# A change to a kernel

A Trainium2 kernel in raw Bass. Each change is traced through the code before it is run; then its result is given, and at the end why.

## The inputs

From the reference program:

~~~python
D_MODEL = 1024
BATCH = 1
SEQ = 512
DEPTH = 2
D_FF = 4 * D_MODEL
NORM_EPS = 1e-6
N_EVEN = (DEPTH + 1) // 2
N_ODD = DEPTH // 2
GDN_HEADS = 8
GDN_HEAD_DIM = 64
GDN_WIDTH = GDN_HEADS * GDN_HEAD_DIM
GDN_CONV = 4
GDN_CHUNK = 64
SC_WIDTH = D_MODEL - GDN_WIDTH
SC_CONV = 3
EVEN_IN = 4 * GDN_WIDTH + 2 * GDN_HEADS + 3 * SC_WIDTH
NSA_HEADS = 16
NSA_HEAD_DIM = D_MODEL // NSA_HEADS
NSA_KV_GROUPS = 4
NSA_HPG = NSA_HEADS // NSA_KV_GROUPS
NSA_KV_WIDTH = NSA_KV_GROUPS * NSA_HEAD_DIM
CMP_BLOCK = 32
CMP_STRIDE = 16
CMP_HIDDEN = 256
SEL_BLOCK = 64
N_SELECT = 16
WINDOW = 512
Q_BLOCK = 128
ODD_IN = NSA_HEADS * NSA_HEAD_DIM + 6 * NSA_KV_WIDTH + 3 * NSA_HEADS
ROPE_THETA = 500000.0
ROPE_DIM = NSA_HEAD_DIM // 4
N_HEADS = D_MODEL // 128
QK_NOPE_DIM = 64
QK_ROPE_DIM = 32
QK_HEAD_DIM = QK_NOPE_DIM + QK_ROPE_DIM
V_HEAD_DIM = 64
ATTN_WIDTH = N_HEADS * V_HEAD_DIM
Q_LORA_RANK = D_MODEL // 4
KV_LORA_RANK = D_MODEL // 4
ROPE_THETA_2 = 10000.0
N_BRANCHES = 2
def setup_inputs(seed=0):
    out = dict(first_inputs(seed))
    for name, value in second_inputs(seed + 1).items():
        if name != "x":
            out[name + "_2"] = value
    return out
def setup_inputs(seed=0):
    import zlib
    import numpy as np
    out = dict(_drawn_inputs(seed))
    spreads = {}
    factors = {'mix_norm': 4.146,
     'mlp_norm': 5.125,
     'final_norm': 5.281,
     'ev_o_norm': 8.0,
     'od_cmp_pos': 3.553,
     'norm_g_2': 4.035,
     'q_latent_g_2': 8.0,
     'kv_latent_g_2': 8.0,
     'w_uq_2': 3.502,
     'q_head_g_2': 8.0,
     'k_head_g_2': 8.0,
     'b_merge_2': 7.545}
    for name, (base, spread) in spreads.items():
        noise = np.random.default_rng([zlib.crc32(name.encode()), seed]).standard_normal(out[name].shape)
        drawn = base * np.exp(spread * noise) if base else spread * noise
        out[name] = jnp.asarray(drawn.astype(out[name].dtype))
    for name, factor in factors.items():
        out[name] = (out[name] * factor).astype(out[name].dtype)
    return out
~~~

## The kernel

This version passes the check below. Parts that the changes do not touch are left out, as marked.

~~~python
import numpy as np
from concourse import mybir
F32 = mybir.dt.float32
F32R = mybir.dt.float32r
BF16 = mybir.dt.bfloat16
ACT = mybir.ActivationFunctionType
ALU = mybir.AluOpType
AX = mybir.AxisListType.X
P = 128
T = 512
D = 1024
KT = D // P
NT = T // P
FF_PARTS = 8
RING = 3
# ... lines 16 to 41 left out
def columns(widths):
    at, out = 0, {}
    for name, width in widths:
        out[name] = (at, width)
        at += width
# ... lines 47 to 59 left out
AB_ROWS = 40
def rope_rows(theta, rot, base, width):
# ... lines 62 to 66 left out
    for r0 in range(base, P, width):
# ... lines 68 to 97 left out
def stream_of(inp):
# ... lines 99 to 126 left out
    ab = np.zeros((D, AB_ROWS), w.dtype)
    ab[:, 0:GDN_H], ab[:, 32:32 + GDN_H] = w[:, 2048:2056], w[:, 2056:2064]
    blocks.append(pad(np.concatenate([ab[k:k + P] for k in range(0, D, P)], 1), TILES * P))
# ... lines 130 to 162 left out
    for l in range(LAYERS2):
        w = inp["w_in_2"][l]
        cq, ckv, kpe, za, uf, zf, ga, gf = np.split(w, np.cumsum([256, 256, 32, 512, 512, 512, 1024]), axis=1)
# ... lines 166 to 282 left out
def plan_core():
    block, bank, split, beside, early = {}, {}, {}, {}, set()
# ... lines 285 to 296 left out
    def gemm(keys, blocks, pool=0, apart=False):
        nonlocal at
        if apart:
            early.update(keys[:-1])
        for key in keys:
            block[key] = (at, at + blocks - 1)
            use(key, pool)
        at += blocks
    def scratch(*key):
        use(key, 1)
    def splits(*keys):
        for key in keys:
            split[key] = len(split)
# ... lines 310 to 315 left out
    def each(name, *rest, n):
        for m in range(n):
            gemm([(name, *rest, m)], 1)
# ... lines 319 to 381 left out
    gemm([("ab",)], 1)
    for t, tile in enumerate(GDN_TILES):
        gemm([tile], 1)
# ... lines 385 to 393 left out
    for m in range(0, KT, 2):
        gemm([("outb", m), ("outb", m + 1)], 1, apart=True)
# ... lines 396 to 406 left out
    for m in range(0, KT, 2):
        gemm([("out", 0, m), ("out", 0, m + 1)], 1, apart=True)
# ... lines 409 to 413 left out
    gemm([("gl_gates",)], 1)
# ... lines 415 to 417 left out
    for key, half in NSA_FRONT:
# ... lines 419 to 421 left out
        else:
            gemm([key], 1)
    scratch("rcol")
    scratch("gateT")
    gemm([("ks", 1)], 1)
# ... lines 427 to 429 left out
    gemm([("v", tt) for tt in range(NT)], 4)
# ... lines 431 to 445 left out
    for l in range(LAYERS2):
# ... lines 447 to 449 left out
        gemm([("kpe", l, 0)], 1, pool=1)
        each("uf", l, n=4)
        for which in (1, 0):
            scratch("lat", l, which)
        splits(*[("cn", l, i) for i in LATENTS])
        gemm([("kn", l, i) for i in range(4)], 1, apart=True)
        gemm([("uq", l, n) for n in range(4)], 1, apart=True)
        gemm([("uq", l, n) for n in range(4, 6)], 1, apart=True)
        turn[0] += 2
        gemm([("v2", l, tt) for tt in range(NT)], 1, apart=True)
# ... lines 460 to 485 left out
    return block, bank, split, beside, early, at, sums
class Core:
    pass
def place(nc, c):
# ... lines 490 to 507 left out
    c.w_hi, at = put("w_hi", [P, RING, TILES * P], at, F32R)
    c.w_lo, at = put("w_lo", [P, RING, TILES * P], at, F32R)
# ... lines 510 to 532 left out
    c.h_hi, _ = put("h_hi", [P, KT, T], h, F32R)
    c.h_lo, _ = put("h_lo", [P, KT, T], h + 16384, F32R)
# ... lines 535 to 618 left out
    c.q_hi, _ = put("q_hi", [P, 4, T], a + 16384, F32R)
    odd = [put(f"u_odd_{i}", [P, 2, T // 2], o + 2048 * i)[0] for i in range(2)]
    o += 4096
    c.head_t, _ = put("head_t", [P, 2, T], a + 16384)
    far, o = put("prob2_far", [P, 2, T], o)
    near = [put(f"prob2_{i}", [P, 2, T], at_rstd + 4096 * i)[0] for i in range(2)]
    c.prob2 = [*near, far]
    c.u_odd = [odd[g // 2][:, g % 2, :] for g in range(FG)]
    c.k_pe_hi, o = put("k_pe_hi", [P, T], o, F32R)
    c.probT2, _ = put("probT2", [P, 2, 2, T], a + 8192)
    c.kpe, _ = put("kpe", [P, T], a + 8192 + 4096)
    c.k_root, _ = put("k_root", [P, 4, T], a)
    c.kn = [far[:, 0, :], far[:, 1, :], c.probT2[:, 0, 0, :], c.probT2[:, 0, 1, :]]
    assert o <= tail, o - tail
    place_gates(c, put, local, at_rstd, a)
    c.u_f, _ = put("u_f", [P, 4, T], a + 16384 + 8192)
def place_gates(c, put, local, at_rstd, a):
    far = local + 57344
    c.t2_hi, _ = put("t2_hi", [P, PAIRS, 4, HALF], local, F32R)
    low, o = put("t2_lo", [P, 3, 4, HALF], local + 40960, F32R)
    low_far, _ = put("t2_lo_far", [P, 1, 4, HALF], far, F32R)
    c.t2_lo = [low[:, i] for i in range(3)] + [low_far[:, 0]]
    c.w_hi_g, o = put("w_hi_g", [P, 2, 4 * SUM_BLOCK], local + 16384 + 512 - 4 * PAIR_SHIFT, F32R)
    c.w_lo_g, o = put("w_lo_g", [P, 2, 4 * SUM_BLOCK], o, F32R)
    o = (o + 63) // 64 * 64
    c.part_g, o = put("part_g", [P, 3, HALF], o)
    c.first_g, o = put("first_g", [P, 2, HALF], o)
    last, o = put("gated_last", [P, T], o)
    assert o <= local + 40960
    at = [at_rstd, at_rstd + 2048, local + 53248, local + 55296, at_rstd + 4096, at_rstd + 6144, far + 4096]
    c.gated = [put(f"gated_{m}", [P, T], offset)[0][:, :] for m, offset in enumerate(at)] + [last[:, :]]
    pairs = [(at[0], at[1]), (at[2], at[3]), (local, local + 4096), (local + 2048, local + 6144)]
    c.m_hi, c.m_lo = [[t[:, k, :] for k in range(4)] + [put(f"{name}_{k}", [P, T], offsets[part], F32R)[0][:, :]
                                                       for k, offsets in enumerate(pairs, 4)]
                      for part, (name, t) in enumerate((("m_hi", c.a_hi), ("m_lo", c.a_lo)))]
def sum_slots(c, i):
    return (c.w_hi_s, c.w_lo_s) if i < UP_SUMS else (c.w_hi_g, c.w_lo_g)
def add_semaphores(nc, ctx, c):
    def sem(name):
        return ctx.enter_context(nc.semaphore(name))
    c.raw_loaded = [sem(f"raw_loaded_{i}") for i in range(RING)]
# ... lines 660 to 665 stand in the diff
    c.phase0_loaded = sem("phase0_loaded")
    c.phase1_loaded = sem("phase1_loaded")
    c.phase2_loaded = sem("phase2_loaded")
    c.out_written = sem("out_written")
    c.w_hi_ready = sem("w_hi_ready")
    c.w_lo_ready = sem("w_lo_ready")
    c.block_used = sem("block_used")
    c.w21_ready = sem("w21_ready")
    c.weight_sums = sem("weight_sums")
    c.s_hi_ready = sem("s_hi_ready")
    c.s_lo_ready = sem("s_lo_ready")
    c.gained = sem("gained")
    c.t_ready = sem("t_ready")
    c.first_ready = sem("first_ready")
    c.relu_ready = sem("relu_ready")
    c.split_src = sem("split_src")
    c.merged = sem("merged")
    c.split_hi = sem("split_hi")
    c.split_lo = sem("split_lo")
    c.vector_step = sem("vector_step")
    c.scalar_step = sem("scalar_step")
    c.sq_ready = sem("sq_ready")
    c.sq_used = sem("sq_used")
    c.sq_lo_ready = sem("sq_lo_ready")
    c.masks_rounded = sem("masks_rounded")
    c.total_ready = sem("total_ready")
    c.total_hi_ready = sem("total_hi_ready")
    c.norm_sq = sem("norm_sq")
    c.norm_sum = sem("norm_sum")
    c.norm_ready = sem("norm_ready")
    c.rstd_ready = sem("rstd_ready")
    c.final_ready = sem("final_ready")
    c.gain_ready = sem("gain_ready")
    c.conv_ready = sem("conv_ready")
    c.silu_done = sem("silu_done")
    c.gate_ready = sem("gate_ready")
    c.sig_ready = sem("sig_ready")
    c.g_e_ready = sem("g_e_ready")
    c.g_ln_ready = sem("g_ln_ready")
    c.g_ready = sem("g_ready")
    c.egt_ready = sem("egt_ready")
# ... lines 707 to 763 left out
def program_tensor(pe, nc, c, block, bank, split, beside, early, sum_blocks):
    mm = nc.tensor.matmul
    ident, ones = c.common[:, 0:P], c.ones_r[:, :].bitcast(F32)
    sums = [0]
    def claim(key):
        b, n, _ = bank[key]
        if n:
            pe.wait_ge(c.bank_read[b], n)
        return c.psum[b]
# ... lines 773 to 784 left out
    def three(out, w_hi, w_lo, x_hi, x_lo, first, last, shared=False):
        mm(out, w_hi, x_lo, start=first, stop=False, skip_group_check=shared)
        mm(out, w_lo, x_hi, start=False, stop=False, skip_group_check=shared)
        return mm(out, w_hi, x_hi, start=False, stop=last, skip_group_check=shared)
    def gemm(key, x_hi, x_lo, tile0=0, needs=None, cols=T, view=None, beside=None, width=P):
        out = claim(key)[0:width, 0:cols]
        if view:
            out = view(out)
        for k in range(len(x_hi)):
            b, t = block[key][0] + (tile0 + k) // TILES, (tile0 + k) % TILES
            if k == 0 or t == 0:
                pe.wait_ge(c.w_lo_ready, b + 1)
            if needs:
                needs(k)
            w = slice(t * width, t * width + width)
            ins = three(out, c.w_hi[:, b % RING, w], c.w_lo[:, b % RING, w], x_hi[k], x_lo[k],
                        k == 0, k == len(x_hi) - 1)
            if t == TILES - 1:
                ins.then_inc(c.block_used, 1)
            elif key in early and k == len(x_hi) - 1:
                ins.then_inc(fill(key), 1)
            if beside:
                beside(k)
    def token_major(keys, x_hi, x_lo, n_in, needs=None, beside=None):
        outs = [claim(key) for key in keys]
        first, last = block[keys[0]]
        for k in range(n_in):
            b, half = first + k // 2, k % 2
            if half == 0:
                pe.wait_ge(c.w_lo_ready, b + 1)
            if needs:
                needs(k)
            w = slice(half * T, half * T + T)
            for tt in range(NT):
                t = slice(tt * P, tt * P + P)
                ins = three(outs[tt][:, :], x_hi[:, k, t], x_lo[:, k, t], c.w_hi[:, b % RING, w], c.w_lo[:, b % RING, w],
                            k == 0, k == n_in - 1)
            if half:
                ins.then_inc(c.block_used, 1)
# ... lines 824 to 826 left out
    def sum_rounded(key, over, n=1):
        out = claim(key)
# ... lines 829 to 835 left out
    def sum_squares(key, over, n=1, rows=P):
        out = claim(key)
# ... lines 838 to 842 left out
    def norm_sum(n):
        i = NORMS.index(n)
        out = claim(("ssq", n))
# ... lines 846 to 853 left out
    def parted(*key, first=0):
        return lambda k: pe.wait_ge(c.split_lo, split[(*key, first + k)] + 1)
    h_hi, h_lo = tiles(c.h_hi), tiles(c.h_lo)
    a_hi, a_lo = tiles(c.a_hi), tiles(c.a_lo)
    def seven(key, half, t_hi, t_lo, w_sums, free=None, ready=None):
        b = block[key][0] + half
        i_sum = sum_blocks.index(b)
        pe.wait_ge(c.w_lo_ready, b + 1)
        pe.wait_ge(c.s_lo_ready, i_sum + 1)
        for n, (_, w, x) in enumerate(SEVEN):
# ... lines 864 to 870 left out
            for k in range(2):
                i = 2 * half + k
                if ready and x < X_11:
                    pe.wait_ge(c.split_lo, split[(*ready, i)] + 1)
                if w < 4:
                    start = w * SUM_BLOCK + k * P - (PAIR_SHIFT if half or w != W_11 else 0)
                    cols = slice(start, start + P)
                    w_hi, w_lo = c.w_hi[:, b % RING, cols], c.w_lo[:, b % RING, cols]
                else:
                    cols = slice((w - 4) * SUM_BLOCK + k * P, (w - 4) * SUM_BLOCK + k * P + P)
                    w_hi, w_lo = w_sums[0][:, i_sum % 2, cols], w_sums[1][:, i_sum % 2, cols]
                if x < X_11:
                    x_hi, x_lo = t_hi[i][:, x, :], t_lo[i][:, x, :]
                else:
                    row, t = 2 * i + (x > X_11), slice(HALF if x == X_22 else 0, T if x == X_22 else HALF)
                    x_hi, x_lo = c.h_hi[:, row, t], c.h_lo[:, row, t]
                mm(out, w_hi, x_lo, start=half == k == n % 2 == 0, stop=False, skip_group_check=True)
                mm(out, w_lo, x_hi, start=False, stop=False, skip_group_check=True)
                ins = mm(out, w_hi, x_hi, start=False, stop=half == k == 1, skip_group_check=True)
            if n == len(SEVEN) - 1:
                ins.then_inc(c.block_used, 1)
            elif half and n % 2:
                ins.then_inc(c.bank_filled[bnk], 1)
    def up_pair(layer, part, g):
        first = (part, g) == UP_PAIRS[0]
        def free(bnk):
            if first:
                pe.wait_ge(c.split_lo, split[("a", layer, int(bnk < 2), bnk)] + 1)
            elif bnk % 2 == 0:
                before = ("a", layer, part, bnk // 2) if g else ("a", layer, part - 1, 2 + bnk // 2)
                pe.wait_ge(c.split_lo, split[before] + 1)
        for half in range(2):
            seven(("up", layer, part, g), half, [c.t_hi[:, i] for i in range(PAIRS)], [c.t_lo[:, i] for i in range(PAIRS)],
                  (c.w_hi_s, c.w_lo_s), free, ("t", 2 * layer + 1) if first else None)
    def down(layer, part, g):
        if g == 0:
            pe.wait_ge(c.split_lo, split[("a", layer, part, NT - 1)] + 1)
        x_hi, x_lo = [tiles(t, NT, part % 2 * NT) for t in (c.a_hi, c.a_lo)]
        for m in range(NT * g, NT * g + NT):
            gemm(("down", layer, part, m), x_hi, x_lo, tile0=m % 2 * NT)
    def mlp(layer):
        n = 2 * layer + 1
        for part, m in FIRST_TILES[:NT]:
            gemm(("tile", layer, part, m), h_hi, h_lo, needs=parted("h", n) if m == 0 else None)
            if m == 0:
                norm_sum(n)
        for part in range(1, FF_PARTS + 1):
            for g in range(2):
                if (part, g) < UP_PAIRS[0]:
                    for m in range(2):
                        pe.wait_ge(c.split_lo, split[("a", layer, 0, m)] + 1)
                        gemm(("tile", layer, part, m), h_hi, h_lo)
# ... lines 923 to 929 stand in the diff
    low, high = pair
    AT = [(c.AT0, c.AT1)[h // 4][:, h % 4, :] for h in range(GDN_H)]
    def gates(key):
        out = claim(key)
        if key[0] == "gT":
            pe.wait_ge(c.g_ready, 1)
            for ch in range(NT):
                ins = nc.tensor.transpose(out[:, AB_ROWS * ch:AB_ROWS * ch + AB_ROWS], c.ab_row[0:AB_ROWS, chunks[ch]],
                                          ident[0:AB_ROWS, 0:AB_ROWS])
        elif key[0] == "gc":
            read(("gT",))
            ins = mm(out[:, 0:32], k0["triu"], c.tok[:, 0, :], start=True, stop=True)
        elif key[0] == "gl":
            read(("gc",))
            ins = mm(out[:, 0:32], ident[:, P - 1:P].to_broadcast([P, P]), c.tok[:, 2, :], start=True, stop=True)
        elif key[0] == "gcr":
            for ch in range(NT):
                ins = nc.tensor.transpose(out[0:8, chunks[ch]], c.tok[:, 2, 8 * ch:8 * ch + 8], ident)
        ins.then_inc(fill(key), 1)
    def grams(name, p):
        keys = [(name, 2 * p + s) for s in range(2)]
        outs = [claim(key) for key in keys]
        read(("l2", 4 + p))
        if name == "qk":
            read(("l2", p))
        for t in chunks:
            for s, r in enumerate(pair):
                ins = mm(outs[s][:, t], c.qkv[r, 4 + p, t], c.qkv[r, p if name == "qk" else 4 + p, t], start=True, stop=True)
                if t is chunks[-1]:
                    ins.then_inc(fill(keys[s]), 1)
    def turned(key, i):
        out = claim(key)
        if key[0] == "vt":
            read(("qkv", i))
        for t in chunks:
            ins = nc.tensor.transpose(out[:, t], c.qkv[:, i, t], ident)
        ins.then_inc(fill(key), 1)
    blocks_of = [(s, ch, 4 * s + ch) for ch in range(NT) for s in range(2)]
    def inverse_64(p):
        keys = [("y5", p, a) for a in range(2)]
        outs = [claim(key) for key in keys]
# ... lines 971 to 980 left out
    def inverse_64_out(p):
        keys = [("d5", p, a) for a in range(2)]
        outs = [claim(key) for key in keys]
# ... lines 984 to 994 left out
    def inverse_128(p):
        out = claim(("y6", p))
# ... lines 997 to 1000 left out
    def inverse_128_out(p):
        out = claim(("d6", p))
# ... lines 1003 to 1008 left out
    def solved_values(p):
        out = claim(("u", p))
# ... lines 1011 to 1015 left out
    def solved_keys(p):
        out = claim(("w", p))
# ... lines 1018 to 1048 left out
    for t, tile in enumerate(GDN_TILES):
        gemm(tile, h_hi, h_lo, beside=beside_tile(t))
# ... lines 1051 to 1056 left out
    def short_half(m):
        gemm(("outb", m), a_hi[4:8], a_lo[4:8], tile0=4 * (m % 2), needs=parted("yb") if m == 0 else None)
# ... lines 1059 to 1066 left out
    def step_state(ch):
        out = claim(("ds", ch))
# ... lines 1069 to 1078 left out
    claim(("o", 0))
# ... lines 1080 to 1082 left out
    for ch in range(1, NT):
# ... lines 1084 to 1087 left out
        out = claim(("ws", ch))
# ... lines 1089 to 1091 left out
        out = claim(("o", ch))
# ... lines 1093 to 1106 left out
    def solved(k):
        pe.wait_ge(c.split_lo, split[("ya", NT - 1)] + 1)
    for m in range(KT):
        gemm(("out", 0, m), a_hi[0:4], a_lo[0:4], tile0=4 * (m % 2), needs=solved if m == 0 else None)
    mlp(0)
    gemm(("gl_gates",), h_hi, h_lo, needs=parted("h", 2))
    norm_sum(2)
    def block_hidden(key, half):
        n, kv, b = 5 * N_CMP, key[1], block[key][half]
        out = c.psum[bank[key][0]] if half else claim(key)
        both = out[:, 0:2 * n].rearrange("p (b g c) -> p b g c", b=2, g=5)
        if not half:
            parted("kc", kv)(1)
        pe.wait_ge(c.w_lo_ready, b + 1)
        for t in range(TILES):
            w, at = slice(t * P, t * P + P), t * KC_RUN + half
            mm(both, c.w_hi[:, b % RING, w], c.kc[:, :, kv, :, at:at + N_CMP], start=half == t == 0, stop=half == 1 and t == TILES - 1,
               skip_group_check=True)
            ins = mm(both[:, 0], c.w_lo[:, b % RING, w], c.kc[:, 0, kv, :, at:at + N_CMP], start=False,
                     stop=half == 1 and t == TILES - 1, skip_group_check=True)
        ins.then_inc(c.block_used, 1)
    for name in ("kc", "vc"):
        for i in range(2):
            gemm((name, i), h_hi, h_lo)
    for key, half in NSA_FRONT:
        if key[0] == "cmp1":
            block_hidden(key, half)
        else:
            gemm(key, h_hi, h_lo)
    out = claim(("rcol",))
    pe.wait_ge(c.norm_ready, NORMS.index(2) + 1)
    for tt in range(NT):
        ins = mm(out[:, tt:tt + 1], c.norm[0:1, NORMS.index(2) % 2, tt * P:tt * P + P], ones[0:1, 0:1], start=True, stop=True)
    ins.then_inc(fill(("rcol",)), 1)
    out = claim(("gateT",))
    pe.wait_ge(c.gate_ready, 1)
    for tt in range(NT):
        ins = nc.tensor.transpose(out[:, 48 * tt:48 * tt + 48], c.gate_row[0:48, tt * P:tt * P + P], ident[0:48, 0:48])
    ins.then_inc(fill(("gateT",)), 1)
    pa = {n: c.params[:, a:a + w] for n, (a, w) in PARAMS.items()}
    out = claim(("kcb",))
# ... lines 1148 to 1150 left out
        ins = mm(out[:, 0:P], pa["cmp_k_w2"][:, k * P:k * P + P], c.hid_k[:, k, :], start=k == 0, stop=k == 1)
    ins.then_inc(fill(("kcb",)), 1)
    gemm(("ks", 1), h_hi, h_lo)
    out = claim(("vcb",))
# ... lines 1155 to 1161 left out
    def block_scores(qt):
        out = claim(("sc", qt))
# ... lines 1164 to 1171 left out
    for qt in range(NT):
        block_scores(qt)
        if qt < 2:
            gemm(("kw", qt), h_hi, h_lo)
    def beside_values(k):
        for name, i in BESIDE_V[k]:
            out = claim(("pcT", i))
# ... lines 1179 to 1182 left out
    token_major([("v", tt) for tt in range(NT)], c.h_hi, c.h_lo, KT, beside=beside_values)
# ... lines 1184 to 1186 left out
    def block_values(j):
        outs[j] = claim(("o1", j))
# ... lines 1189 to 1239 left out
    for m in range(KT):
        gemm(("out", 1, m), a_hi, a_lo, needs=(lambda k: read(("o1", k))) if m == 0 else None)
    mlp(1)
    k2 = {n: c.phase2[:, a:a + w] for n, (a, w) in PHASE2.items()}
    for l in range(LAYERS2):
        for name, n in (("ckv", 2), ("cq", 2), ("kpe", 1), ("uf", 4)):
            for i in range(n):
                gemm((name, l, i), h_hi, h_lo, needs=parted("h", 4 + l) if name == "ckv" and i == 0 else None)
# ... lines 1248 to 1251 left out
                if name == "uf" and i < 2:
                    at, out = sums[0], claim(("lat", l, 1 - i))
# ... lines 1254 to 1257 left out
        out = claim(("hs2", l, "rope"))
# ... lines 1259 to 1262 left out
        for i in range(4):
            gemm(("kn", l, i), cn_hi[2:4], cn_lo[2:4], tile0=2 * i, needs=parted("cn", l, first=2) if i == 0 else None)
        if l == 0:
            pe.wait_ge(c.phase2_loaded, 16)
        for h in range(6):
            gemm(("uq", l, h), cn_hi[0:2], cn_lo[0:2], tile0=2 * h if h < 4 else 2 * h - 4, needs=parted("cn", l) if h == 0 else None)
# ... lines 1269 to 1271 left out
        def query_sums(first, last):
            if not q_sums:
                q_sums.append(claim(("hs2", l, "q"))[:, 0:NT * MLA_H].rearrange("p (n h) -> p n h", n=NT))
# ... lines 1275 to 1284 left out
        pe.wait_ge(c.w_lo_ready, b + 1)
        for tt in range(NT):
            out, t = claim(("v2", l, tt)), slice(tt * P, tt * P + P)
            for k in range(2):
                w = slice(k * T, k * T + T)
                ins = three(out[:, :], c.cn_hi[:, 2 + k, t], c.cn_lo[:, 2 + k, t], c.w_hi[:, b % RING, w], c.w_lo[:, b % RING, w],
                            k == 0, k == 1)
            ins.then_inc(fill(("v2", l, tt)) if tt < NT - 1 else c.block_used, 1)
# ... lines 1293 to 1322 left out
        def values(n):
            j, qt = MLA_ITEMS[n]
            if qt == 0:
                outs[j] = claim(("o2", l, j))
# ... lines 1327 to 1342 left out
        for z in range(8):
            gemm((("za", "zf")[z // 4], l, z % 4), h_hi, h_lo, beside=lambda k: first_items(z, k))
# ... lines 1345 to 1355 left out
                values(2 * q - 2)
        pe.wait_ge(c.u_even_ready, (FG + 1) * (l + 1))
        for g in range(FG):
            for k in range(FK):
                key, t = ("dd", l, g, k), slice(k * P, k * P + P)
                out = claim(key)
                if g == k == 0:
                    mm(out[:, HALF:HALF + 2 * FG], k2["dft_d"][:, 0:P], c.u_ends, start=True, stop=True)
                mm(out[:, 0:P], c.u_f[:, g, 1 + k * P:1 + k * P + P], k2["dft_d"][:, 0:P], start=True, stop=True)
                mm(out[:, P:2 * P], c.u_odd[g][:, t], k2["dft_d"][:, P:2 * P], start=True, stop=True).then_inc(fill(key), 1)
        outs = [claim(("f", l, g)) for g in range(FG)]
        b = block[("f", l, 0)][0]
        pe.wait_ge(c.w_lo_ready, b + 1)
        for g in range(FG):
            for k in range(FK):
                read(("dd", l, g, k))
                for part in range(2):
                    t, w, d = [slice(at, at + n) for at, n in ((part * HALF, HALF), (k * T + part * HALF, HALF), (part * P, P))]
                    ins = three(outs[g][:, t], c.d_hi[:, k, g, d], c.d_lo[:, k, g, d], c.w_hi[:, b % RING, w], c.w_lo[:, b % RING, w],
                                k == part == 0, k == FK - 1, shared=True)
                if k == FK - 1:
                    ins.then_inc(fill(("f", l, g)) if g < FG - 1 else c.block_used, 1)
        def merged(branch, p):
            for m in (2 * p, 2 * p + 1):
                def needs(k):
                    if p == 0:
                        pe.wait_ge((c.oa_lo, c.rows_lo)[branch], 4 * l + k + 1)
                    elif branch and k == 0:
                        pe.wait_ge(c.split_lo, split[("m", l, m - 2)] + 1)
                gemm(("y", l, branch, m), a_hi[4 * branch:4 * branch + 4], a_lo[4 * branch:4 * branch + 4], tile0=4 * (m % 2), needs=needs)
        for p in range(PLAIN_GATES):
            for m in (2 * p, 2 * p + 1):
                gemm(("ga", l, m), h_hi, h_lo)
            merged(0, p)
        for n, (branch, p) in enumerate(GATE_PAIRS):
            for half in range(2):
                seven(("gate", l, branch, p), half, [c.t2_hi[:, i] for i in range(PAIRS)], c.t2_lo, (c.w_hi_g, c.w_lo_g),
                      ready=None if n else ("t2", l))
            merged(branch, p)
        for m in range(KT):
# ... lines 1396 to 1402 stand in the diff
        return
    key = {1: ("out", 0, k), 2: ("down", 0, FF_PARTS - 1, k), 3: ("out", 1, k), "final": ("down", 1, FF_PARTS - 1, k),
           5: ("out2", 0, k)}[n]
    b, use, _ = bank[key]
    eng.wait_ge(c.bank_read[b], use + 1)
def norm_gain(c, pa, n, k):
    if n == "final":
        return c.tiny[:, 24 + k:25 + k]
    name, first = {0: ("mix_norm", 0), 1: ("mlp_norm", 0), 2: ("mix_norm", KT), 3: ("mlp_norm", KT), 5: ("norm2", KT)}[n]
    return pa[name][:, first + k:first + k + 1]
def by_phase(row):
    return row.rearrange("p (h c) -> p h c", h=8)
def block_positions(pa):
    return pa["cmp_pos"].rearrange("p (c h) -> p h c", c=2)
def source_numbers(split):
    return {key: n for n, key in enumerate(k for k in split if k[0] == "cn")}
def program_scalar(act, nc, c, block, bank, split, beside, early, n_blocks, sums, squares_behind):
    f = nc.scalar.activation
    source = source_numbers(split)
    pa = {n: c.params[:, a:a + w] for n, (a, w) in PARAMS.items()}
    eps = pa["eps"]
    count = {"w": 0, "w21": 0, "s_hi": 0, "sq": 0, "used": 0, "rstd": 0, "step": 0, "norm_sq": 0}
    reader = [None, None]
    def weights(upto):
        while count["w"] <= min(upto, n_blocks - 1):
            b = count["w"]
            act.wait_ge(c.raw_loaded[b % RING], 16 * (b // RING + 1))
            if b >= RING:
                act.wait_ge(c.block_used, b - RING + 1)
            n = TILES * (P if b else AB_ROWS)
            if b in sums:
                w21(b)
                sums_hi(b)
            cols = slice(0, n)
            if b in sums:
                end = 4 * SUM_BLOCK if sums.index(b) % 2 else 3 * SUM_BLOCK
                cols, to = slice(SUM_BLOCK, end), slice(SUM_BLOCK - PAIR_SHIFT, end - PAIR_SHIFT)
                ins = f(c.w_hi[:, b % RING, to], c.raw[:, b % RING, cols], ACT.Copy)
                cols = slice(end, n)
            if cols.start < n:
                ins = f(c.w_hi[:, b % RING, cols], c.raw[:, b % RING, cols], ACT.Copy)
            ins.then_inc(c.w_hi_ready, 1)
            count["w"] += 1
    def w21(b):
# ... lines 1447 to 1456 left out
        elif i >= UP_SUMS and (i - UP_SUMS) % (2 * len(GATE_PAIRS)) == 0:
            act.wait_ge(c.split_lo, split[("t2", (i - UP_SUMS) // (2 * len(GATE_PAIRS)), PAIRS - 1)] + 1)
        f(c.psum[SUM_BANKS[0]][:, 0:SUM_BLOCK], c.raw[:, b % RING, 0:SUM_BLOCK], ACT.Copy).then_inc(c.w21_ready, 1)
    def sums_hi(b):
# ... lines 1461 to 1465 left out
        if i > 1:
            act.wait_ge(c.block_used, sums[i - 2] + 1)
        f(sum_slots(c, i)[0][:, i % 2, :], c.pairs[SUM_BANKS[0] // 2][:, :, :].rearrange("p b t -> p (b t)"), ACT.Copy).then_inc(c.s_hi_ready, 1)
    def product(key):
# ... lines 1470 to 1472 left out
        act.wait_ge(c.block_used, block[key][1] + 1)
# ... lines 1474 to 1502 left out
    def log_mean(dst, key, width, n=1, rows=P):
        count["used"] += n
        act.wait_ge(c.sq_used, count["used"])
        f(dst, c.psum[bank[key][0]][0:rows, :], ACT.Ln, bias=eps[0:rows, :], scale=1.0 / width).then_inc(release(key), 1)
    def rstds(keys, width, n=1):
        outs = [c.rstd[:, (count["rstd"] + i) % 2, :] for i in range(len(keys))]
        for key, out in zip(keys, outs):
            log_mean(out, key, width, n)
# ... lines 1511 to 1514 left out
    def hi(key, dst, after=None):
# ... lines 1516 to 1519 left out
        f(dst, c.stage[:, split[key] % 3, :], ACT.Copy).then_inc(c.split_hi, 1)
# ... lines 1521 to 1538 left out
    def norm_hi(n, k):
        f(c.h_hi[:, k, :], c.x[:, k, :], ACT.Copy, scale=norm_gain(c, pa, n, k)).then_inc(c.split_hi, 1)
# ... lines 1541 to 1560 left out
    def mlp(layer):
        norm_n = 2 * layer + 1
        tile, first_pair = [block[("tile", layer, *key)][0] for key in FIRST_TILES], block[("up", layer, *UP_PAIRS[0])][0]
        def gained(i):
            if i:
                act.wait_ge(c.split_lo, split[("t", norm_n, i - 1)] + 1)
# ... lines 1567 to 1570 left out
        def input_sums_hi(i):
            act.wait_ge(c.t_ready, layer * PAIRS + i + 1)
            f(c.t_hi[:, i, :, :].rearrange("p b t -> p (b t)"),
              c.pairs[INPUT_BANKS[0] // 2][:, :, :].rearrange("p b t -> p (b t)"), ACT.Copy).then_inc(c.split_hi, 1)
        def squared(part, m, b):
# ... lines 1576 to 1578 left out
            f(y[:, :], y[:, :], ACT.Square).then_inc(c.split_hi, 1)
# ... lines 1580 to 1587 left out
        gained(2)
        squared(0, 0, 0)
        squared(0, 1, 1)
        input_sums_hi(2)
        weights(tile[5])
        gained(3)
        squared(0, 2, 2)
        input_sums_hi(3)
        weights(tile[5] + 1)
        squared(0, 3, 3)
        w21(first_pair)
        weights(tile[5] + 2)
        sums_hi(first_pair)
        squared(1, 0, 0)
        w21(first_pair + 1)
        weights(first_pair)
        squared(1, 1, 1)
        sums_hi(first_pair + 1)
        weights(first_pair + 1)
        for n, (part, g) in enumerate(UP_PAIRS):
            key, down = ("up", layer, part, g), block[("down", layer, part - 1, NT * g)][0]
            ahead = block[("up", layer, *UP_PAIRS[n + 1])][0] if n + 1 < len(UP_PAIRS) else None
            weights(down)
            if ahead:
                w21(ahead)
            weights(down + 1)
            if ahead:
                sums_hi(ahead)
            f(c.first[:, n % 2, :], filled((*key, 0))[:, 0:HALF], ACT.Copy).then_inc(c.first_ready, 1)
            if ahead:
                w21(ahead + 1)
                weights(ahead)
            squared(part, 2 * g, 0)
            squared(part, 2 * g + 1, 2)
            if ahead:
                sums_hi(ahead + 1)
                weights(ahead + 1)
        products_before_norm((2, "final")[layer], "down", layer, FF_PARTS - 1)
    act.dma_start(c.params[:, 0:PARAMS_FIRST], c.in_params[:, 0:PARAMS_FIRST]).then_inc(c.params_loaded, 16)
    act.wait_ge(c.params_loaded, 16)
# ... lines 1628 to 1634 stand in the diff
    weights(1)
    for k in range(KT):
        if k == 3:
            weights(2)
        norm_square(0, k)
    weights(3)
    act.wait_ge(c.common_loaded, 16)
    f(c.ones_r[:, :], c.common[:, P:2 * P], ACT.Copy).then_inc(c.masks_rounded, 1)
    act.wait_ge(c.phase0_loaded, 16)
    f(c.blk64_r[:, :], c.phase0[:, PHASE0["blk64"][0]:PHASE0["blk64"][0] + P], ACT.Copy).then_inc(c.masks_rounded, 1)
    norm_root(0)
    act.wait_ge(c.params_rest, 16)
    weights(4)
    act.wait_ge(c.g_e_ready, 1)
    step(f(c.e_row[ab, :], c.e_row[ab, :], ACT.Exp, scale=-1.0))
    f(c.e_row[ab, :], c.e_row[ab, :], ACT.Ln, bias=c.ones_r[ab, 0:1].bitcast(F32)).then_inc(c.g_ln_ready, 1)
    def head_roots(*tiles):
        outs = [c.psum[bank[("l2", i)][0]][:, :] for i in tiles]
        for out in outs:
            count["used"] += 1
            act.wait_ge(c.sq_used, count["used"])
            ins = f(out, out, ACT.Ln, bias=eps, scale=1.0)
        step(ins)
        for out in outs:
            f(out, out, ACT.Exp, scale=-0.5).then_inc(c.l2_root, 1)
    def head_square(i):
        read(("qkv", i))
        if i < 4:
            square_parts(c.qkv[:, i, :], i // 2)
        else:
            square(c.qkv[:, i, :])
    def beside_tile(t):
        for k in range(KT):
            for key in BESIDE.get((t, k), ()):
                if key[0] == "gcr":
                    read(key)
                    act.dma_start(c.row_dram[0:GDN_H, :], c.gc_row[0:GDN_H, :]).then_inc(c.row_saved, 16)
                elif key[0] == "vt":
                    f(c.vtok[:, :, :].rearrange("p n d -> p (n d)"), filled(key)[:, :], ACT.Copy).then_inc(release(key), 1)
                    if key[1] == 0:
# ... lines 1675 to 1776 left out
    def step_hi(ch):
        key, cols = ("ya", ch), slice(ch * P, ch * P + P)
        read(("o", ch))
        f(c.a_hi[:, 0:4, cols], c.stage[:, split[key] % 3, :].rearrange("p (a i) -> p a i", a=4), ACT.Copy).then_inc(c.split_hi, 1)
# ... lines 1781 to 1804 left out
    for kv in range(2):
        f(by_phase(c.kc_hi[:, kv, 4, :])[:, :, 0:2], block_positions(pa), ACT.Copy).then_inc(c.kc_hi_ready, 1)
        for i in range(2):
# ... lines 1808 to 1810 left out
            tile = c.stage[:, split[key] % 3, :]
# ... lines 1812 to 1815 left out
            ins.then_inc(c.split_hi, 1)
# ... lines 1817 to 1849 left out
        ins = f(c.kcb[rows, :, s, :], src, ACT.Copy)
# ... lines 1851 to 1889 left out
    act.wait_ge(c.block_used, block[("v", 0)][1] + 1)
# ... lines 1891 to 1919 left out
    for l in range(LAYERS2):
# ... lines 1921 to 2043 left out
        def inputs(i):
# ... lines 2045 to 2048 left out
            else:
                act.wait_ge(c.split_lo, split[("t2", l, i - 2)] + 1)
            f(c.psum[banks[1]][:, HALF:T], c.h_hi[:, 2 * i, HALF:T].bitcast(F32), ACT.Copy).then_inc(c.gained, 1)
        def inputs_hi(i):
            act.wait_ge(c.t_ready, 2 * PAIRS + l * PAIRS + i + 1)
            f(c.t2_hi[:, i, :, :].rearrange("p b t -> p (b t)"),
              c.pairs[GATE_INPUT_BANKS[i][0] // 2][:, :, :].rearrange("p b t -> p (b t)"), ACT.Copy).then_inc(c.split_hi, 1)
# ... lines 2056 to 2058 left out
        def merged_hi(m):
            act.wait_ge(c.merged, l * KT + m + 1)
            f(c.m_hi[m], c.psum[bank[("y", l, 1, m)][0]][:, :], ACT.Copy).then_inc(c.split_hi, 1)
# ... lines 2062 to 2130 left out
def program_vector(dve, nc, c, block, bank, split, early, sums):
    v = nc.vector
    tt_op, stt = v.tensor_tensor, v.scalar_tensor_tensor
    source = source_numbers(split)
# ... lines 2135 to 2137 left out
    def product(key):
        if key in early:
            return filled(key)
        dve.wait_ge(c.block_used, block[key][1] + 1)
# ... lines 2142 to 2159 left out
    def stage(key, writes=True):
        if writes and split[key] >= 3:
            dve.wait_ge(c.split_lo, split[key] - 2)
        return c.stage[:, split[key] % 3, :]
    def lo(key, hi, dst):
        dve.wait_ge(c.split_hi, split[key] + 1)
        tt_op(dst, stage(key, False), hi.bitcast(F32), ALU.subtract).then_inc(c.split_lo, 1)
    def norm_lo(n, k):
        h = 4 if n == "final" else n
        dve.wait_ge(c.split_hi, split[("h", h, k)] + 1)
        stt(c.h_lo[:, k, :], c.x[:, k, :], norm_gain(c, pa, n, k), c.h_hi[:, k, :].bitcast(F32), ALU.mult, ALU.subtract)\
            .then_inc(c.split_lo, 1)
# ... lines 2172 to 2229 left out
    def pair_outputs(key, n, first, parts):
# ... lines 2231 to 2245 left out
        dve.wait_ge(c.block_used, block[key][0] + 2)
        tt_op(bank_2[:, left], bank_3[:, left], u3, ALU.add).then_inc(release((*key, 3)), 1)
    def mlp(layer, next_norm):
# ... lines 2249 to 2260 left out
        def input_sums_lo(i):
            dve.wait_ge(c.split_hi, split[("t", norm_n, i)] + 1)
            hi_part, lo_part = [t[:, i, :, :].rearrange("p b t -> p (b t)") for t in (c.t_hi, c.t_lo)]
            tt_op(lo_part, c.pairs[INPUT_BANKS[0] // 2][:, :, :].rearrange("p b t -> p (b t)"), hi_part.bitcast(F32), ALU.subtract)                .then_inc(c.split_lo, 1)
        def rectified(b):
            stt(c.psum[b][:, :], c.psum[b][:, :], 0.0, r, ALU.max, ALU.mult).then_inc(c.relu_ready, 1)
        def squared_lo(part, m, b):
            dve.wait_ge(c.split_hi, split[("a", layer, part, m)] + 1)
            at = part % 2 * NT + m
            tt_op(c.a_lo[:, at, :], c.psum[b][:, :], c.a_hi[:, at, :].bitcast(F32), ALU.subtract).then_inc(c.split_lo, 1)
# ... lines 2271 to 2330 left out
    ab = slice(0, AB_ROWS)
    x_row, e_row = c.ab_row[ab, :], c.e_row[ab, :]
    key = ("ab",)
    tt_op(x_row, product(key)[ab, :], r[ab, :], ALU.mult).then_inc(release(key), 1)
    read(key)
    step(v.tensor_scalar(x_row, x_row, pa["ab_sign"][ab, :], pa["dt_bias"][ab, :], ALU.mult, ALU.add))
# ... lines 2337 to 2359 left out
    def beside_tile(t, steps):
        for k in steps:
            for key in BESIDE.get((t, k), ()):
                if key[0] == "gT":
                    out = filled(key)[:, 0:NT * AB_ROWS].rearrange("p (n e) -> p n e", e=AB_ROWS)
# ... lines 2365 to 2460 left out
    for t, tile in enumerate(GDN_TILES):
# ... lines 2462 to 2483 left out
        if t == 0:
# ... lines 2485 to 2487 left out
            v.tensor_scalar(x_row, x_row, c.tiny[ab, 0:1], -1.0, ALU.mult, ALU.mult).then_inc(c.g_ready, 1)
# ... lines 2489 to 2511 left out
    def step_lo(ch):
        key, cols = ("ya", ch), slice(ch * P, ch * P + P)
        dve.wait_ge(c.split_hi, split[key] + 1)
        tt_op(c.a_lo[:, 0:4, cols], tiles_of(stage(key, False), 4), c.a_hi[:, 0:4, cols].bitcast(F32), ALU.subtract)\
            .then_inc(c.split_lo, 1)
# ... lines 2517 to 2557 left out
    for n in range(5):
# ... lines 2559 to 2562 left out
        if n:
# ... lines 2564 to 2569 left out
            dve.wait_ge(c.split_hi, split[key] + 1)
# ... lines 2571 to 2577 left out
            ins.then_inc(c.split_lo, 1)
# ... lines 2579 to 2684 left out
    for l in range(LAYERS2):
# ... lines 2686 to 2820 left out
        def inputs(i):
            left, right = slice(0, HALF), slice(HALF, T)
            b, d = [c.psum[n] for n in GATE_INPUT_BANKS[i]]
            (high_1, high_2), (low_1, low_2) = [[t[:, 2 * i + n, :].bitcast(F32) for n in range(2)] for t in (c.h_hi, c.h_lo)]
# ... lines 2825 to 2837 left out
        def inputs_lo(i):
            dve.wait_ge(c.split_hi, split[("t2", l, i)] + 1)
            hi_part, lo_part = [t.rearrange("p b t -> p (b t)") for t in (c.t2_hi[:, i], c.t2_lo[i])]
            tt_op(lo_part, c.pairs[GATE_INPUT_BANKS[i][0] // 2][:, :, :].rearrange("p b t -> p (b t)"), hi_part.bitcast(F32), ALU.subtract)\
                .then_inc(c.split_lo, 1)
# ... lines 2843 to 2857 left out
        def merged_lo(m):
            dve.wait_ge(c.split_hi, split[("m", l, m)] + 1)
            tt_op(c.m_lo[m], c.psum[bank[("y", l, 1, m)][0]][:, :], c.m_hi[m].bitcast(F32), ALU.subtract).then_inc(c.split_lo, 1)
# ... lines 2861 to 2895 left out
            if branch and p:
                merged_lo(2 * p - 2)
                merged_lo(2 * p - 1)
            if ahead:
                weight_sums_lo(at + 3)
            pair_outputs(key, (2 * len(UP_PAIRS)) + l * len(GATE_PAIRS) + n, c.first_g[:, n % 2, :], [c.part_g[:, i, :] for i in range(3)])
            for i in range(2):
                read((*key, 2 * i + 1))
                gate_rooted(branch, 2 * p + i, (*key, 2 * i), c.psum[2 * i])
            if ahead:
                weight_sums(at + 4)
            gated(branch, 2 * p)
            if ahead:
                weight_sums_lo(at + 4)
            gated(branch, 2 * p + 1)
        merged_lo(KT - 2)
        merged_lo(KT - 1)
        if l < LAYERS2 - 1:
            sums_before_norm(5 + l, "out2", l)
        else:
            for m in range(KT):
                add_to_x(("out2", l, m), m)
def rope_keys_hi(c, l):
    return [c.k_pe_hi[:, :], c.norm_r[:, 1 - NORMS.index(4 + l) % 2, :]]
def squares_before(l):
    return 8 + 4 + l * (4 + 1 + 4 + 6)
def build(nc, in_x, in_weights, in_common, in_phase0, in_phase1, in_phase2, in_params, out):
    from contextlib import ExitStack
    block, bank, split, beside, early, n_blocks, sums = plan_core()
    assert in_weights.shape[0] == n_blocks, (in_weights.shape, n_blocks)
    ctx = ExitStack()
    with ctx:
        c = Core()
        c.in_common, c.in_phase0, c.in_phase1, c.in_phase2, c.in_params = in_common, in_phase0, in_phase1, in_phase2, in_params
        place(nc, c)
        c.pairs = [ctx.enter_context(nc.psum_tensor(f"banks{2 * i}", [P, 2, T], F32)) for i in range(4)]
        c.ld_dram, c.inv_dram, c.invT_dram = [nc.dram_tensor(name, [P, BASE * BASE], F32)[:, :]
                                              for name in ("ld_dram", "inv_dram", "invT_dram")]
        c.row_dram = nc.dram_tensor("row_dram", [2 * GDN_H, T], F32)[:, :]
        c.psum = [c.pairs[i // 2][:, i % 2, :] for i in range(8)]
        add_semaphores(nc, ctx, c)
# ... lines 2937 to 2945 stand in the diff
                sp.dma_start(c.raw[:, b, :], in_weights[b]).then_inc(c.raw_loaded[b], 16)
            sp.dma_start(c.common[:, :], c.in_common).then_inc(c.common_loaded, 16)
            sp.dma_start(c.params[:, PARAMS_FIRST:], c.in_params[:, PARAMS_FIRST:]).then_inc(c.params_rest, 16)
            sp.dma_start(c.phase0[:, :], c.in_phase0).then_inc(c.phase0_loaded, 16)
            for b in range(RING, n_blocks):
                sp.wait_ge(c.w_lo_ready, b - RING + 1)
                sp.dma_start(c.raw[:, b % RING, :], in_weights[b]).then_inc(c.raw_loaded[b % RING], 16)
            for m in range(KT):
                bnk, use, _ = bank[("out2", LAYERS2 - 1, m)]
                sp.wait_ge(c.bank_read[bnk], use + 1)
                sp.dma_start(out[m * P:m * P + P, :], c.x[:, m, :]).then_inc(c.out_written, 16)
            sp.wait_ge(c.out_written, 16 * KT)
        squares_behind = []
        @blocks.scalar
        def _(act):
            program_scalar(act, nc, c, block, bank, split, beside, early, n_blocks, sums, squares_behind)
        @blocks.gpsimd
        def _(pool):
            def low_part(slot, first, end, shift):
                to = slice(first - shift, end - shift)
                return nc.gpsimd.tensor_tensor(c.w_lo[:, slot, to], c.raw[:, slot, first:end],
                                               c.w_hi[:, slot, to].bitcast(F32), ALU.subtract)
            def square_low(i):
                pool.wait_ge(c.sq_ready, i + 1)
                nc.gpsimd.tensor_tensor(c.sq_lo[:, i % 2, :], c.sq[:, i % 2, :], c.sq_hi[:, i % 2, :].bitcast(F32), ALU.subtract)\
                    .then_inc(c.sq_lo_ready, 1)
            def attention_low(l, j):
                pool.wait_ge(c.oa_hi, 4 * l + j + 1)
                nc.gpsimd.tensor_tensor(c.a_lo[:, j, :], c.stage[:, j % 3, :], c.a_hi[:, j, :].bitcast(F32), ALU.subtract)\
                    .then_inc(c.oa_lo, 1)
            def rows_gate(l, g):
                key, y = ("f", l, g), c.u_f[:, g, :]
                pool.wait_ge(c.bank_read[bank[key][0]], bank[key][1] + 1)
                pool.wait_ge(c.z_ready, 2 * l + 2)
                nc.gpsimd.tensor_tensor(y, y, c.z_f[:, g, :], ALU.mult).then_inc(c.rows_gated, 1)
            def rows_low(l, g):
                pool.wait_ge(c.rows_hi, l * FG + g + 1)
                nc.gpsimd.tensor_tensor(c.a_lo[:, 4 + g, :], c.u_f[:, g, :], c.a_hi[:, 4 + g, :].bitcast(F32),
                                        ALU.subtract).then_inc(c.rows_lo, 1)
            first_gate = {block[("ga", l, 0)][0]: l for l in range(LAYERS2)}
            for b in range(n_blocks):
# ... lines 2987 to 2996 left out
                pool.wait_ge(c.w_hi_ready, b + 1)
                n, end = TILES * (P if b else AB_ROWS), 0
# ... lines 2999 to 3003 left out
                ins.then_inc(c.w_lo_ready, 1)
        @blocks.vector
        def _(dve):
            program_vector(dve, nc, c, block, bank, split, early, sums)
        @blocks.tensor
        def _(pe):
            program_tensor(pe, nc, c, block, bank, split, beside, early, sums)
def kernel(**inputs):
# ... lines 3012 to 3015 left out
    arrays = {
        "in_x": np.ascontiguousarray(inp["x"][0].T), "in_weights": stream_of(inp), "in_common": common, "in_phase0": phase0,
# ... lines 3018 to 3025 left out
~~~

## The check

Each version is built for the chip and then run in the instruction-level simulator with its race detector on. The run must end, and the outputs must be finite and agree with the reference within bounds. A version can fail by a data race, a semaphore race, a deadlock, NaN or inf, wrong values, a read of memory that it has not written, or a refusal by the build. The simulator fills memory that was never written with NaN and refuses most reads of bytes that still belong to an earlier tile.

## Change 1, to the kernel above

~~~diff
--- before.py
+++ after.py
@@ -660,6 +660,7 @@
     c.bank_filled = [sem(f"bank_filled_{i}") for i in range(8)]
     c.bank_read = [sem(f"bank_read_{i}") for i in range(8)]
     c.x_loaded = [sem(f"x_loaded_{i}") for i in range(4)]
+    c.x_second = sem("x_second")
     c.common_loaded = sem("common_loaded")
     c.params_loaded = sem("params_loaded")
     c.params_rest = sem("params_rest")
@@ -923,7 +924,18 @@
                 elif part < FF_PARTS:
                     up_pair(layer, part, g)
                 down(layer, part - 1, g)
-    gemm(("ab",), h_hi, h_lo, needs=parted("h", 0), width=AB_ROWS)
+    out = claim(("ab",))[0:AB_ROWS, :]
+    pe.wait_ge(c.w_hi_ready, 1)
+    for k in range(KT):
+        w = slice(k * AB_ROWS, k * AB_ROWS + AB_ROWS)
+        pe.wait_ge(c.split_hi, split[("h", 0, k)] + 1)
+        mm(out, c.w_hi[:, 0, w], h_hi[k], start=k == 0, stop=False)
+        pe.wait_ge(c.split_lo, split[("h", 0, k)] + 1)
+        mm(out, c.w_hi[:, 0, w], h_lo[k], start=False, stop=False)
+    pe.wait_ge(c.w_lo_ready, 1)
+    for k in range(KT):
+        ins = mm(out, c.w_lo[:, 0, k * AB_ROWS:k * AB_ROWS + AB_ROWS], h_hi[k], start=False, stop=k == KT - 1)
+    ins.then_inc(c.block_used, 1)
     k0 = {n: c.phase0[:, a:a + w] for n, (a, w) in PHASE0.items()}
     chunks = [slice(ch * P, ch * P + P) for ch in range(NT)]
     pair = [slice(64 * s, 64 * s + 64) for s in range(2)]
@@ -1396,7 +1408,7 @@
             gemm(("out2", l, m), c.m_hi, c.m_lo, needs=parted("m", l) if m == 0 else None)
 def x_final(eng, c, bank, n, k):
     if n == 0:
-        eng.wait_ge(c.x_loaded[k // 2], 16)
+        eng.wait_ge(c.x_loaded[k // 2] if k != 1 else c.x_second, 16)
         return
     if n == 4:
         eng.wait_ge(c.final_ready, k + 1)
@@ -1628,7 +1640,7 @@
     ab = slice(0, AB_ROWS)
     f(c.tiny[ab, 0:1], pa["a_log"][ab, :], ACT.Exp)
     for k in range(KT):
-        if k == 2:
+        if k == 1:
             weights(0)
         x_final(act, c, bank, 0, k)
         norm_hi(0, k)
@@ -2937,9 +2949,11 @@
         blocks = ctx.enter_context(nc.Block())
         @blocks.sync
         def _(sp):
-            for i in range(KT // 2):
-                if i == 1:
+            for k in range(2):
+                sp.dma_start(c.x[:, k, :], in_x[k * P:(k + 1) * P, :]).then_inc((c.x_loaded[0], c.x_second)[k], 16)
+                if k == 0:
                     sp.dma_start(c.raw[:, 0, 0:TILES * AB_ROWS], in_weights[0][:, 0:TILES * AB_ROWS]).then_inc(c.raw_loaded[0], 16)
+            for i in range(1, KT // 2):
                 sp.dma_start(c.x[:, 2 * i:2 * i + 2, :], in_x[2 * i * P:2 * (i + 1) * P, :].rearrange("(k p) t -> p k t", p=P))\
                     .then_inc(c.x_loaded[i], 16)
             for b in range(1, RING):
~~~

### Trace

1. The hunks, in the diff's order.
 - `add_semaphores`: one new semaphore, `c.x_second`.
 - `program_tensor`: the call `gemm(("ab",), ...)` becomes open code. It touches the bank of `("ab",)`, slot 0 of `w_hi` and `w_lo`, `h_hi`, `h_lo`, `w_hi_ready`, `w_lo_ready`, `split_hi`, `split_lo`, `block_used`.
 - `x_final`: for `n == 0`, tile `k == 1` waits on `x_second`; other k keep `x_loaded[k // 2]`.
 - `program_scalar`: `weights(0)` moves from before k = 2 to before k = 1.
 - sync queue: the first pair of x tiles is loaded by two DMAs, with the load of weight block 0 between them.

2. The semaphore. The printed list holds 23 array entries and about fifty single names, with 57 lines left out. The Trainium skill gives 256 per NeuronCore. One more is small growth and the exact total is not printed.

3. The loads. Trip k = 0: `c.x[:, 0, :]` from `in_x[0:128, :]`, `x_loaded[0]` += 16; then raw slot 0, columns 0 to 319 (8 * 40), `raw_loaded[0]` += 16. Trip k = 1: `c.x[:, 1, :]` from rows 128 to 255, `x_second` += 16. The second loop covers i = 1, 2, 3: tiles 2-3, 4-5, 6-7 from rows 256, 512, 768, on `x_loaded[1..3]`. All eight tiles are written once, shapes [128, 512] on both sides for the split ones. Could two DMAs now share a semaphore, so that 16 is met by a mixture? The DMA page of the Trainium skill warns of exactly that and says that only the full 16 means landed. Here each of the five x transfers has its own semaphore, and `raw_loaded[0]` still gets its first 16 from block 0; block 3 comes only after `w_lo_ready >= 1`. The mixture cannot arise.

4. The waits for x. `x_final` gives k = 0 `x_loaded[0]`, k = 1 `x_second`, k = 2 and 3 `x_loaded[1]`, k = 7 `x_loaded[3]`, all at 16. Could a reader of tile 1 still trust `x_loaded[0]`? The printed ScalarE loop calls `x_final(act, c, bank, 0, k)` before `norm_hi(0, k)`. VectorE's `norm_lo` reads `c.x[:, k, :]` after `dve.wait_ge(c.split_hi, split[("h", h, k)] + 1)`, an increment on the ScalarE instruction that itself follows the tile's wait. Any left-out caller that goes through `x_final` gets the new semaphore as well. No printed line waits on `x_loaded` directly elsewhere.

5. `weights(0)` before tile 1. With b = 0 it waits for `raw_loaded[0] >= 16`, skips the `b >= RING` wait, takes n = 320 and writes `w_hi` slot 0, then `w_hi_ready` = 1. Could ScalarE stall for ever? The sync queue issues x tile 0, raw 0 and x tile 1 with no wait among them, so the wait is met. `weights(1)` after the loop finds `count["w"] == 1`, as before. Blocks 1 and 2 keep their place behind the x loads.

6. The new matmul loop, operands. `claim(("ab",))[0:40, :]` is [40, 512] fp32, one bank; the old code took `[0:width, 0:cols]` with the same 40 and 512. `c.w_hi[:, 0, k*40:k*40+40]` is [128, 40] F32R, the old slot being `b % RING` = 0 and column `t * width`. Moving tiles are `h_hi[k]`, `h_lo[k]`, both [128, 512]. TensorE reads SBUF and writes PSUM, as it must.

7. Terms and flags. First loop, k = 0: w_hi·h_hi with start, then w_hi·h_lo without. k = 3: both accumulate. k = 7: both accumulate with `stop=False`. Second loop: w_lo·h_hi for k = 0 to 7, stop only at 7. That is 24 products, the same three per tile that `three` gave. Could the reorder lose the first product? The PSUM page says that `start`'s `first_mm` clears bits of the bank, and a later matmul without it adds where the bit is set. The single start covers all 40 rows and 512 columns, and the rest address the same region. No other matmul is printed between them. The sum differs from the old one by rounding order only.

8. Data order for `w_hi` and `h_hi`. The old code waited for `w_lo_ready >= 1` and `split_lo`, which implied the hi parts. Now `h_hi[k]` is read on `split_hi >= split[("h", 0, k)] + 1`, the very value VectorE uses in `norm_lo`, and `norm_hi` increments it on the writing activation. `w_hi` is read on `w_hi_ready >= 1`, put on the activation covering columns 0 to 319. Block 0 is not split in two there unless it is in `sums`, whose users are the up and gate blocks. GpSimd reads the same `w_hi` for `low_part` at this time; two reads do not conflict. `h_lo[k]` is read after `split_lo`, and `w_lo` after `w_lo_ready >= 1`. In the second loop `h_hi` was already awaited for every k.

9. Can slot 0 be overwritten early? ScalarE rewrites `w_hi` slot 0 for block 3 after `block_used >= 1`. That increment now rides on the last of the 24 matmuls. The TensorE page says that matmuls complete in program order, so all earlier reads of `w_hi` and `w_lo` are finished then. Raw slot 0 is reloaded after `w_lo_ready >= 1`, past both of its readers.

10. The consumer and the counts. VectorE takes `product(("ab",))`, and the key is not in `early`, since `gemm([("ab",)], 1)` has no `apart`. It waits for `block_used >= 1`, so the bank is complete. The old loop also incremented `block_used` once, at t = 7, so every later count stands.

11. Deadlock. TensorE waits on `w_hi_ready` 1, then `split_hi` and `split_lo` per tile, then `w_lo_ready` 1. All are conditions that the old call needed, directly or by implication, before it could finish. ScalarE's printed loop for `norm_hi` waits on loads only. VectorE's `norm_lo` waits on `split_hi`. GpSimd's lines 2987 to 2996 are left out, but at b = 0 the old kernel needed its `w_lo_ready` too.

12. Names. `out`, `w`, `k`, `ins` become locals of `program_tensor`; the printed nested functions assign or take their own, and `out` is reassigned later by `claim`.

13. Forecast. No fault stands. The riskiest new access is the read of `h_hi` and `w_hi` before their low parts exist; `pe.wait_ge(c.split_hi, split[("h", 0, k)] + 1)` and `pe.wait_ge(c.w_hi_ready, 1)` close it. What remains is a left-out line that waits on `x_loaded[0]` for tile 1 by itself. The version should pass.

Verdict before the run: it passes the check (chance of passing: 92 in 100).

### Result

The version passed the check.

## Why change 1 passed

A near version failed with a semaphore race:

~~~text
SemaphoreRace: Activation (I-836) waits for semaphore $119 x_loaded_0 >= 16, which can be met by SP (I-188) (incremented it to 16) and also by SP (I-190) (incremented it to 32): on hardware the wait may pass after either.
~~~

From that version to this one:

~~~diff
--- before.py
+++ after.py
@@ -661,4 +661,5 @@
     c.bank_read = [sem(f"bank_read_{i}") for i in range(8)]
     c.x_loaded = [sem(f"x_loaded_{i}") for i in range(4)]
+    c.x_second = sem("x_second")
     c.common_loaded = sem("common_loaded")
     c.params_loaded = sem("params_loaded")
@@ -1408,5 +1409,5 @@
 def x_final(eng, c, bank, n, k):
     if n == 0:
-        eng.wait_ge(c.x_loaded[k // 2], 32 if k == 1 else 16)
+        eng.wait_ge(c.x_loaded[k // 2] if k != 1 else c.x_second, 16)
         return
     if n == 4:
@@ -2950,5 +2951,5 @@
         def _(sp):
             for k in range(2):
-                sp.dma_start(c.x[:, k, :], in_x[k * P:(k + 1) * P, :]).then_inc(c.x_loaded[0], 16)
+                sp.dma_start(c.x[:, k, :], in_x[k * P:(k + 1) * P, :]).then_inc((c.x_loaded[0], c.x_second)[k], 16)
                 if k == 0:
                     sp.dma_start(c.raw[:, 0, 0:TILES * AB_ROWS], in_weights[0][:, 0:TILES * AB_ROWS]).then_inc(c.raw_loaded[0], 16)
~~~

The easiest place to break is the split of the first x load. Two DMAs now fill tiles 0 and 1, and ScalarE must tell them apart.

In the near version both carried `.then_inc(c.x_loaded[0], 16)`, and `x_final` waited for 16 on tile 0 and 32 on tile 1. The message names that wait: Activation waits for `x_loaded_0 >= 16`, "which can be met by SP (I-188) (incremented it to 16) and also by SP (I-190) (incremented it to 32)". Nothing ordered the second DMA's increment after ScalarE's wait or after the first DMA's increment. The Trainium skill's DMA page gives the chip side: a DMA's engines finish independently, so with two in flight on one semaphore, 16 can be reached by a mixture while tile 0 has not fully landed.

Here `.then_inc((c.x_loaded[0], c.x_second)[k], 16)` gives each transfer its own semaphore, and `c.x_loaded[k // 2] if k != 1 else c.x_second` makes each wait follow its own tile. The rule comes from the message and that page.

The reordered matmuls hold too: `h_hi[k]` is read after its `split_hi` count, `w_hi` after `w_hi_ready`, and the last matmul alone increments `block_used`.

The trace in hindsight. The forecast was right. Step 3 decided it: it asked whether two DMAs could share a semaphore and found a separate one for each x transfer; step 4 followed the matching waits.

Step 2 is false in "The printed list holds 23 array entries and about fifty single names": the printed arrays are `raw_loaded` 3, `bank_filled` 8, `bank_read` 8 and `x_loaded` 4, which is 23, but the single names printed before the gap count 44. Nothing rests on it.

The pass settles for the simulator the doubts left by step 2's unprinted total, step 4's unprinted callers, step 8's `sums` membership of block 0 and step 11's left-out GpSimd lines.

To carry over. When one DMA is split into two that can be in flight together and are awaited separately, check that each has its own semaphore and that every wait for a piece names the semaphore of that piece.
